# Vector engine self-ordering: the step-counter helper and all its call sites

A Trainium2 kernel in raw Bass, reviewed for correctness before it was run.

## The reference

~~~python
import jax, jax.numpy as jnp
from jax import lax
import numpy as np
D_MODEL = 1024
BATCH = 1
SEQ = 1024
DEPTH = 1
MIX_WIDTH = D_MODEL
POOL_WINDOWS = (2, 4, 8, 16)
N_POOL_GROUPS = 4
POOL_WIDTH = D_MODEL // 4
POOL_GROUP = POOL_WIDTH // N_POOL_GROUPS
CONV_WIDTH = D_MODEL // 4
CONV_HEADS = 4
CONV_K = 3
HEAD_DIM = 64
N_Q_HEADS = (D_MODEL // 2) // HEAD_DIM
N_KV_HEADS = 2
GQA_GROUP = N_Q_HEADS // N_KV_HEADS
Q_WIDTH = N_Q_HEADS * HEAD_DIM
KV_WIDTH = N_KV_HEADS * HEAD_DIM
WINDOW = 128
BLOCK = 128
IN_SIZES = (POOL_WIDTH, CONV_WIDTH, CONV_WIDTH, CONV_WIDTH, Q_WIDTH, KV_WIDTH, KV_WIDTH)
IN_WIDTH = POOL_WIDTH + 3 * CONV_WIDTH + Q_WIDTH + 2 * KV_WIDTH
D_FF = 2816
EPS = 1e-6
NEG_INF = -1e30
kernel_name = "hybrid_pool_conv_swa_sink_block"
def rms_norm(x, g):
    xf = x.astype(jnp.float32)
    y = xf * lax.rsqrt(jnp.mean(xf * xf, axis=-1, keepdims=True) + EPS)
    return (y * g.astype(jnp.float32)).astype(x.dtype)
def causal_dwconv(u, w):
    k = w.shape[0]
    s = u.shape[1]
    up = jnp.pad(u, ((0, 0), (k - 1, 0), (0, 0)))
    y = up[:, 0:s, :] * w[0]
    for j in range(1, k):
        y = y + up[:, j:j + s, :] * w[j]
    return y
def pool_mixer(u, w_grp, scale):
    bn, s, _ = u.shape
    uf = u.astype(jnp.float32)
    cs = jnp.pad(jnp.cumsum(uf, axis=1), ((0, 0), (1, 0), (0, 0)))
    cnt_base = jnp.arange(1, s + 1, dtype=jnp.int32)
    outs = []
    for g, w in enumerate(POOL_WINDOWS):
        c = cs[:, :, g * POOL_GROUP:(g + 1) * POOL_GROUP]
        lagged = jnp.pad(c, ((0, 0), (w - 1, 0), (0, 0)))[:, :s, :]
        cnt = jnp.minimum(cnt_base, w).astype(jnp.float32)
        mean = (c[:, 1:, :] - lagged) / cnt[None, :, None]
        outs.append(mean - uf[:, :, g * POOL_GROUP:(g + 1) * POOL_GROUP])
    d = jnp.stack(outs, axis=2)
    y = jnp.einsum('bsgc,gcd->bsgd', d, w_grp.astype(jnp.float32)).reshape(bn, s, POOL_WIDTH)
    return (y * scale.astype(jnp.float32)).astype(u.dtype)
def swa_sink_attention(q, k, v, sinks):
    bn, s, _ = q.shape
    nb = s // BLOCK
    qb = q.reshape(bn, nb, BLOCK, N_KV_HEADS, GQA_GROUP, HEAD_DIM)
    kb = k.reshape(bn, nb, BLOCK, N_KV_HEADS, HEAD_DIM)
    vb = v.reshape(bn, nb, BLOCK, N_KV_HEADS, HEAD_DIM)
    pad = ((0, 0), (1, 0), (0, 0), (0, 0), (0, 0))
    kk = jnp.concatenate([jnp.pad(kb, pad)[:, :nb], kb], axis=2)
    vv = jnp.concatenate([jnp.pad(vb, pad)[:, :nb], vb], axis=2)
    scores = jnp.einsum('bnqhgd,bnkhd->bnhgqk', qb, kk,
                        preferred_element_type=jnp.float32) * (HEAD_DIM ** -0.5)
    blk = jnp.arange(nb, dtype=jnp.int32)[:, None, None] * BLOCK
    qpos = blk + jnp.arange(BLOCK, dtype=jnp.int32)[None, :, None]
    kpos = blk - BLOCK + jnp.arange(2 * BLOCK, dtype=jnp.int32)[None, None, :]
    diff = qpos - kpos
    mask = (diff >= 0) & (diff < WINDOW) & (kpos >= 0)
    scores = jnp.where(mask[None, :, None, None, :, :], scores, NEG_INF)
    sink = jnp.broadcast_to(
        sinks.astype(jnp.float32).reshape(1, 1, N_KV_HEADS, GQA_GROUP, 1, 1),
        scores.shape[:-1] + (1,))
    probs = jax.nn.softmax(jnp.concatenate([scores, sink], axis=-1), axis=-1)[..., :2 * BLOCK]
    out = jnp.einsum('bnhgqk,bnkhd->bnqhgd', probs.astype(vv.dtype), vv)
    return out.reshape(bn, s, Q_WIDTH)
def setup_inputs(seed: int = 0) -> dict:
    key = jax.random.key(seed)
    ks = jax.random.split(key, 16)
    f32 = jnp.float32
    def nrm(k, shape, scale):
        return jax.random.normal(k, shape, f32) * scale
    def gain(k, width):
        return 1.0 + 0.1 * jax.random.normal(k, (DEPTH, width), f32)
    return {
        "x": nrm(ks[0], (BATCH, SEQ, D_MODEL), 1.0),
        "norm_mix_pre": gain(ks[1], D_MODEL),
        "w_in": nrm(ks[2], (DEPTH, D_MODEL, IN_WIDTH), D_MODEL ** -0.5),
        "pool_w": nrm(ks[3], (DEPTH, N_POOL_GROUPS, POOL_GROUP, POOL_GROUP), POOL_GROUP ** -0.5),
        "pool_scale": gain(ks[4], POOL_WIDTH),
        "conv_w": nrm(ks[5], (DEPTH, CONV_K, CONV_WIDTH), CONV_K ** -0.5),
        "attn_sinks": nrm(ks[6], (DEPTH, N_Q_HEADS), 0.5),
        "w_o": nrm(ks[7], (DEPTH, MIX_WIDTH, D_MODEL), MIX_WIDTH ** -0.5),
        "norm_mix_post": gain(ks[8], D_MODEL),
        "norm_ffn_pre": gain(ks[9], D_MODEL),
        "ffn_w_up": nrm(ks[10], (DEPTH, D_MODEL, 2 * D_FF), D_MODEL ** -0.5),
        "ffn_conv_w": nrm(ks[11], (DEPTH, CONV_K, 2 * D_FF), CONV_K ** -0.5),
        "ffn_conv_b": nrm(ks[12], (DEPTH, 2 * D_FF), 0.02),
        "ffn_w_down": nrm(ks[13], (DEPTH, D_FF, D_MODEL), D_FF ** -0.5),
        "norm_ffn_post": gain(ks[14], D_MODEL),
    }
def reference(x, norm_mix_pre, w_in, pool_w, pool_scale, conv_w, attn_sinks, w_o,
              norm_mix_post, norm_ffn_pre, ffn_w_up, ffn_conv_w, ffn_conv_b, ffn_w_down,
              norm_ffn_post):
    offsets = []
    acc = 0
    for sz in IN_SIZES[:-1]:
        acc += sz
        offsets.append(acc)
    for l in range(DEPTH):
        h = rms_norm(x, norm_mix_pre[l])
        proj = jnp.einsum('bsd,de->bse', h, w_in[l])
        u_pool, g_b, g_c, u_conv, q, k, v = jnp.split(proj, offsets, axis=-1)
        y_pool = pool_mixer(u_pool, pool_w[l], pool_scale[l])
        y_conv = g_b * causal_dwconv(g_c * u_conv, conv_w[l])
        y_attn = swa_sink_attention(q, k, v, attn_sinks[l])
        mix = jnp.einsum('bse,ed->bsd', jnp.concatenate([y_pool, y_conv, y_attn], axis=-1), w_o[l])
        x = x + rms_norm(mix, norm_mix_post[l])
        h = rms_norm(x, norm_ffn_pre[l])
        up = causal_dwconv(jnp.einsum('bsd,df->bsf', h, ffn_w_up[l]), ffn_conv_w[l]) + ffn_conv_b[l]
        gate, val = jnp.split(up, 2, axis=-1)
        ff = jnp.einsum('bsf,fd->bsd', jax.nn.silu(gate) * val, ffn_w_down[l])
        x = x + rms_norm(ff, norm_ffn_post[l])
    return x
_drawn_inputs = setup_inputs
def setup_inputs(seed=0):
    import zlib
    import numpy as np
    out = dict(_drawn_inputs(seed))
    spreads = {}
    factors = {'attn_sinks': 8.0, 'ffn_conv_b': 3.532}
    for name, (base, spread) in spreads.items():
        noise = np.random.default_rng([zlib.crc32(name.encode()), seed]).standard_normal(out[name].shape)
        drawn = base * np.exp(spread * noise) if base else spread * noise
        out[name] = __import__('jax').numpy.asarray(drawn.astype(out[name].dtype))
    for name, factor in factors.items():
        out[name] = (out[name] * factor).astype(out[name].dtype)
    return out
~~~

## The kernel before

This version passed the check below.

Parts that the change does not touch are left out, as marked.

~~~python
from contextlib import ExitStack
import concourse.bass as bass
import numpy as np
from concourse import mybir
F32 = mybir.dt.float32
F32R = mybir.dt.float32r
U32 = mybir.dt.uint32
ALU = mybir.AluOpType
ACT = mybir.ActivationFunctionType
AX = mybir.AxisListType
P = 128
SEQ = 1024
DM = 1024
KD = DM // P
NT = SEQ // P
HALF = 512
IN_W = 1792
NIN = IN_W // P
DFF = 2816
NF = DFF // P
HD = 64
NH = 8
EPS = 1e-6
QK_SCALE = HD ** -0.5
NEG = -1e30
PAD = 16
POOL_WINDOWS = (2, 4, 8, 16)
RAW = 4
SPLIT = 2
# ... lines 30 to 32 left out
IN_ORDER = (12, 13, 8, 9, 10, 11, 0, 1, 4, 6, 2, 5, 7, 3)
UNITS = 2 * NT
TAIL = 4
def build(nc, consts, x, norm_mix_pre, w_in, pool_w, pool_scale, conv_w, attn_sinks, w_o,
          norm_mix_post, norm_ffn_pre, ffn_w_up, ffn_conv_w, ffn_conv_b, ffn_w_down,
          norm_ffn_post, out):
    x2_dram = nc.dram_tensor("x2_dram", (SEQ, DM), F32, kind="Internal").ap()
# ... lines 40 to 42 left out
    NC = consts.shape[1]
    ctx = ExitStack()
    with ctx:
        def alloc(stack, name, shape, dt=F32):
            return stack.enter_context(nc.sbuf_tensor(name, shape, dt))
        def sem(name):
            return ctx.enter_context(nc.semaphore(name))
# ... lines 50 to 58 left out
        meansq = alloc(ctx, "meansq", [P, 32])
        rstd = alloc(ctx, "rstd", [P, 32])
        power = alloc(ctx, "power", [P, 1])
        small = alloc(ctx, "small", [P, 2, 6, 4])
        gain_a = alloc(ctx, "gain_a", [P, DM])
        h1 = ExitStack()
        qT = alloc(h1, "qT", [P, 4, SEQ])
        kT = alloc(h1, "kT", [P, 2, SEQ])
        v_tok = alloc(h1, "v_tok", [P, NT, P])
        pool_mat = alloc(h1, "pool_mat", [P, 2, P])
# ... lines 69 to 80 left out
        w_tail_lo = alloc(h3, "w_tail_lo", [P, TAIL, DM], F32R)
        ob = alloc(h3, "ob", [P, 2, DM])
        x2f = alloc(h3, "x2f", [P, 2, DM])
        h3.close()
# ... lines 85 to 102 left out
        pt_prev = alloc(xb_, "pt_prev", [P, 4, P])
        pool_u = alloc(xb_, "pool_u", [P, PAD + SEQ])
        sum_a = alloc(xb_, "sum_a", [P, PAD + SEQ])
        sum_b = alloc(xb_, "sum_b", [P, PAD + SEQ])
        pool_d = alloc(xb_, "pool_d", [P, 2, SEQ])
        gate_y = alloc(xb_, "gate_y", [P, SEQ])
        conv_in = alloc(xb_, "conv_in", [P, SEQ])
        xb_.close()
        xc = ExitStack()
# ... lines 112 to 119 left out
        x2_ = ExitStack()
        act_raw = alloc(x2_, "act_raw", [P, NF, SEQ])
        yg = alloc(x2_, "yg", [P, 2, SEQ])
        ahi = alloc(x2_, "ahi", [P, 2, HALF], F32R)
        alo = alloc(x2_, "alo", [P, 2, HALF], F32R)
        x2_.close()
        v_chan = pool_d[:, 1, :]
        ps = ctx.enter_context(nc.psum_tensor("ps", [P, 8, HALF], F32))
# ... lines 128 to 132 left out
        prev_ok = cst[:, 3 * P:4 * P]
        inv_cnt = cst[:, 4 * P:4 * P + 2 * PAD].rearrange("p (i c) -> p i c", i=2)
        inv_w = cst[:, 4 * P + 2 * PAD:4 * P + 2 * PAD + 2]
        def pool_sc(i):
            return par_a[:, 4 * NF + i:4 * NF + i + 1]
        def conv_tap(j, c):
            at = 4 * NF + 2 + 2 * j + c
            return par_a[:, at:at + 1]
        def ffn_tap(j, f):
            return par_b[:, bass.ds(f, 1)] if j == 2 else par_a[:, bass.ds(2 * NF * j + f, 1)]
        def ffn_bias(f):
# ... lines 144 to 176 left out
        s_masked = sem("scores_masked")
        negmax = sem("negmax_ready")
        expd = sem("exp_done")
        p_norm = sem("probs_normed")
        p_turned = sem("probs_transposed")
        p_masked = sem("probs_masked")
        pv_done = sem("pv_done")
        pv_out = sem("pv_copied")
        pads = sem("pads_zeroed")
        pool_in = sem("pool_u_ready")
        pool_ready = sem("pool_d_ready")
        pool_out = sem("pool_out_ready")
        gate_in = sem("g_c_ready")
        conv_v = sem("conv_in_ready")
        conv_y = sem("conv_y_started")
        mix_conv = sem("mix_conv_ready")
        mix_rounded = sem("mix_rounded")
        mix_split = sem("mix_split")
        wo_done = sem("wo_done")
        wo_norm = sem("wo_normed")
        x2_ready = sem("x2_ready")
        up_done = sem("up_done")
        yg_started = sem("gate_started")
        yv_started = sem("value_started")
        silu_done = sem("silu_done")
        up_freed = sem("up_convolved")
        act_ready = sem("act_ready")
        a_rounded = sem("act_rounded")
        a_split = sem("act_split")
        down_tok = sem("down_token_tiles")
        tail_done = sem("down_tail_done")
        ff_act = sem("ff_copied_by_scalar")
        ff_dve = sem("ff_copied_by_vector")
        final = sem("out_tile_ready")
        dve_step = sem("dve_step")
        block = ctx.enter_context(nc.Block())
        class Steps:
            def __init__(self, eng, signal):
                self.eng, self.signal, self.n = eng, signal, 0
            def after(self, instruction):
                instruction.then_inc(self.signal, 1)
                self.n = self.n + 1
                self.eng.wait_ge(self.signal, self.n)
        use_of = [n + (n > 2) for n in range(NIN)]
        POOL_USE = NIN + 1
        taken = [(k_ready, 1), (v_ready, 1), (q_act, 1), (vt_ready, 1), (q_act, 2), (q_dve, 1),
                 (q_act, 3), (pool_in, 1), (pool_in, 2), (gate_in, 1), (conv_v, 1),
                 (mix_conv, 1), (gate_in, 2), (conv_v, 2), (mix_conv, 2), (pool_out, 1),
                 (pool_out, 2)]
        def turn_banks(i):
            return (4 + 2 * (i % 2) if i < NT else 2 + 4 * (i % 2)), 2
        def wo_bank(t):
            return 4 * (t % 2)
        score_view = banks(4).rearrange("p (i w j) -> p i w j", w=2, j=P)
        NQ = 6
        @block.sync
        def _(sp):
            def buffer_free(n):
                if not isinstance(n, int) or n >= RAW:
                    sp.wait_ge(w_split, n - RAW + 1)
            def load_in(n):
                c = IN_ORDER[n]
                buffer_free(n)
                sp.dma_start(wraw[:, n % RAW, :].rearrange("p (k c) -> p k c", k=KD),
                             w_in_v[:, :, c * P:(c + 1) * P]).then_inc(landed[n % RAW], 16)
            def load_wo(k):
                n = W_O0 + k
                buffer_free(n)
                sp.dma_start(wraw[:, n % RAW, :], w_o[0, k * P:(k + 1) * P, :])\
                  .then_inc(landed[n % RAW], 16)
            def load_up(n, slot, pair, val):
                buffer_free(n)
                sp.dma_start(wraw[:, slot, :].rearrange("p (k c) -> p k c", k=KD),
                             w_up_v[:, :, bass.ds(pair * P + val * DFF, P)])\
                  .then_inc(landed[slot], 16)
            def load_down(n, slot, k):
                buffer_free(n)
                sp.dma_start(wraw[:, slot, :], ffn_w_down[0, bass.ds(k * P, P), :])\
                  .then_inc(landed[slot], 16)
            def load_x(t):
                if t >= 3:
# ... lines 258 to 311 left out
            with sp.Fori(0, 4) as it:
                load_down(d1 + NQ + 4 * it, (d1 + NQ) % RAW, NQ + 4 * it)
                sp.wait_ge(final, it + 1)
                sp.dma_start(out_d[bass.ds(it * P, P), :], ob[:, 0, :]).then_inc(out_saved[0], 16)
                sp.dma_start(x2f[:, 0, :], x2_dram[bass.ds(it * P + P, P), :])\
                  .then_inc(x2_in[0], 16)
                for j in range(1, 4):
                    load_down(d1 + NQ + 4 * it + j, (d1 + NQ + j) % RAW, NQ + 4 * it + j)
            for t in range(4, NT):
# ... lines 321 to 325 left out
                sp.wait_ge(final, t + 1)
                sp.dma_start(out_d[t * P:(t + 1) * P, :], ob[:, t % 2, :])\
                  .then_inc(out_saved[t % 2], 16)
            sp.wait_ge(out_saved[0], 16 * 6)
            sp.wait_ge(out_saved[1], 16 * 2)
        @block.gpsimd
        def _(pool):
# ... lines 333 to 340 left out
            def root(i, seen):
# ... lines 342 to 344 left out
                pool.wait_ge(ms_ready, seen)
                pool.tensor_tensor(rstd[:, i:i + 1], meansq[:, i:i + 1], power[:, :], ALU.pow)\
                    .then_inc(rstd_ready, 1)
            for i in range(NT):
                root(i, i + 1)
            pool.wait_ge(ht_split, NT)
            for buf in (pool_u, sum_a, sum_b):
                pool.memset(buf[:, 0:PAD], 0.0).then_inc(pads, 1)
            for i in range(NT, 3 * NT):
                root(i, i + 1)
# ... lines 355 to 359 left out
        def _(act):
# ... lines 361 to 371 left out
            act.dma_start(sinks[:, :], attn_sinks.broadcast_to([P, NH])).then_inc(consts_in, 16)
            def round_weight(base, q, hi, slot):
                n = base + RAW * q
                act.wait_ge(landed[base % RAW], 16 * (base // RAW + 1 + q))
                act.activation(hi[:, slot, :], wraw[:, base % RAW, :], ACT.Copy)\
                   .then_inc(w_rounded, 1)
            def round_ring(n):
# ... lines 379 to 401 left out
            def take(m):
                act.wait_ge(proj_done, m + 1)
                return banks(2 * (m % 2))
            src = take(0)
            for kv in range(2):
                last = act.activation(kT[0:HD, kv, :], src[kv * HD:(kv + 1) * HD, :], ACT.Copy)
            last.then_inc(k_half, 1)
            round_ring(2)
# ... lines 410 to 421 left out
            def exps(u):
# ... lines 423 to 425 left out
                for i in range(4):
                    act.activation(prob[:, u % 2, i, :], s_sb[:, u % 2, i, :], ACT.Exp,
                                   bias=small[:, u % 2, 1, i:i + 1], scale=QK_SCALE,
                                   accum_out=small[:, u % 2, 3, i:i + 1])
                act.activation(small[:, u % 2, 4, :], small[:, u % 2, 2, :], ACT.Exp)\
                   .then_inc(expd, 1)
            def copy_attended(u):
# ... lines 433 to 436 left out
            def evacuate(s):
                if s < 2:
                    if s == 0:
                        act.wait_ge(pads, 3)
                    else:
                        act.wait_ge(pool_ready, 1)
                    act.activation(pool_u[:, PAD:], take(7 + s), ACT.Copy).then_inc(pool_in, 1)
                elif s % 3 == 2:
                    if s == 5:
# ... lines 446 to 487 left out
            for t in range(NT):
                src = wo_bank(t)
                act.wait_ge(wo_done, t + 1)
                if t >= 2:
                    act.wait_ge(x2_saved[t % 2], 16 * (t // 2))
                act.activation(x2b[:, t % 2, :], banks(src), ACT.Square,
                               accum_out=sumsq[:, NT + 2 * t:NT + 2 * t + 1]).then_inc(squared, 1)
                if t + 2 < NT:
# ... lines 496 to 505 left out
            def up_step(q, j, first=False):
# ... lines 507 to 512 left out
                act.activation(yg[:, j, :], banks(4 * j), ACT.Identity, bias=ffn_bias(pair),
                               scale=ffn_tap(2, pair)).then_inc(yg_started, 1)
                act.wait_ge(up_done, 2 * pair + 2)
                round_weight(base + 1, q, whi, 1)
                act.activation(act_raw[:, bass.ds(pair, 1), :].rearrange("p o c -> p (o c)"),
                               banks(4 * j + 2), ACT.Identity, bias=ffn_bias(pair + NF),
                               scale=ffn_tap(2, pair + NF)).then_inc(yv_started, 1)
                act.wait_ge(up_freed, 2 * pair + 1)
                act.activation(yg[:, j, :], yg[:, j, :], ACT.Silu).then_inc(silu_done, 1)
# ... lines 522 to 528 left out
            def act_part(k, half):
                return act_raw[:, bass.ds(k, 1), half * HALF:(half + 1) * HALF]\
                    .rearrange("p o c -> p (o c)")
            def round_act(k, half, hi, slot):
                if half == 0:
                    act.wait_ge(act_ready, k + 1)
                act.activation(hi[:, slot, :], act_part(k, half), ACT.Copy).then_inc(a_rounded, 1)
            def down_step(base, q, k, half):
                act.wait_ge(down_tok, 4 * (base - DOWN0 + RAW * q - 1))
                round_weight(base, q, whi, base % 2)
                round_act(k, half, ahi, base % 2)
            round_act(0, 0, ahi, 0)
            round_act(1, 0, ahi, 1)
            with act.Fori(0, (NF - 2) // 4) as it:
                for j in range(4):
                    down_step(DOWN0 + 2 + j, it, 2 + 4 * it + j, 0)
            d1 = DOWN0 + NF
            down_step(d1, 0, 0, 1)
            for t in (0, 2):
                act.wait_ge(down_tok, 4 * (NF - 1) + t + 1)
                act.activation(ff[:, t, :], banks(2 * t), ACT.Copy).then_inc(ff_act, 1)
            down_step(d1 + 1, 0, 1, 1)
            act.wait_ge(ff_dve, 2)
            act.wait_ge(ff_act, 2)
            with act.Fori(0, 4) as it:
                for j in range(4):
                    down_step(d1 + 2 + j, it, 2 + 4 * it + j, 1)
                    if j == 0:
                        act.activation(ob[:, 0, :], ff[:, bass.ds(it, 1), :]
                                       .rearrange("p o c -> p (o c)"), ACT.Square,
                                       accum_out=sumsq[:, 3 * NT:3 * NT + 1]).then_inc(squared, 1)
                act.wait_ge(out_saved[0], 16 * it + 16)
            for j in range(TAIL):
                round_weight(d1 + NF - TAIL + j, 0, w_tail_hi, j)
                round_act(NF - TAIL + j, 1, a_tail_hi, j)
            for t in range(4):
                act.wait_ge(tail_done, t + 1)
                if t == 2:
                    act.wait_ge(out_saved[0], 16 * 5)
                if t == 3:
                    act.wait_ge(out_saved[1], 16)
                act.activation(ob[:, t % 2, :], banks(2 * t), ACT.Square,
                               accum_out=sumsq[:, 3 * NT + 4 + t:3 * NT + 5 + t])\
                   .then_inc(squared, 1)
        @block.vector
        def _(dve):
            own = Steps(dve, dve_step)
            def low_weight(base, q, hi, lo, slot):
                n = base + RAW * q
                dve.wait_ge(w_rounded, n + 1)
                dve.tensor_tensor(lo[:, slot, :], wraw[:, base % RAW, :], hi[:, slot, :],
                                  ALU.subtract).then_inc(w_split, 1)
            def low_ring(n):
                r = n if n < W_O0 else n - KD
                low_weight(n, 0, whi, wlo, r % SPLIT)
            def norm_x(t):
                if t == 0:
                    dve.wait_ge(gain_in, 16)
                dve.wait_ge(rstd_ready, t + 1)
                dve.scalar_tensor_tensor(hrow_a[:, t % 2, :], xin[:, t % 3, :], rstd[:, t:t + 1],
                                         gain_a[:, :], ALU.mult, ALU.mult)\
                   .then_inc(hrow_ready, 1)
            def low_h(i, hi, lo):
                dve.wait_ge(ht_rounded, i + 1)
                flat = "p k c -> p (k c)"
                dve.tensor_tensor(lo[:, i % NT, :, :].rearrange(flat), banks(*turn_banks(i)),
                                  hi[:, i % NT, :, :].rearrange(flat), ALU.subtract)\
                   .then_inc(ht_split, 1)
            for i in range(NT + 2):
                if i == 3:
                    low_ring(0)
                if i == 5:
                    low_ring(1)
                if i < NT:
                    norm_x(i)
                if i == 1:
                    dve.wait_ge(consts_in, 16 * 7)
                    dve.tensor_scalar(neg_sinks[:, :], sinks[:, :], -1.0, None, ALU.mult)\
                       .then_inc(par_ok, 1)
                if i == 4:
                    dve.wait_ge(par_turned, 1)
                    dve.tensor_copy(par_a[:, :], ps[:, 0, 0:4 * NF + 8]).then_inc(par_ok, 1)
                    dve.tensor_copy(par_b[:, :], ps[:, 1, 0:4 * NF]).then_inc(par_ok, 1)
                if i >= 2:
                    low_h(i - 2, hhi, hlo)
            def take(m):
                dve.wait_ge(proj_done, m + 1)
                return banks(2 * (m % 2))
            dve.wait_ge(par_ok, 3)
            dve.wait_ge(set_, 3)
            dve.wait_ge(k_half, 1)
            src = take(0)
            for kv in range(2):
                last = dve.tensor_copy(kT[HD:P, kv, :], src[kv * HD:(kv + 1) * HD, :])
            last.then_inc(k_ready, 1)
            low_ring(2)
            low_ring(3)
            low_ring(4)
            dve.tensor_copy(v_tok[:, :, :].rearrange("p b c -> p (b c)"), take(3))\
               .then_inc(vt_ready, 1)
            low_ring(5)
            dve.tensor_copy(qT[:, 2, :], take(5)).then_inc(q_dve, 1)
            low_ring(6)
            sink_view = [x[:, :].rearrange("p (v g e) -> p v e g", v=2, g=2)
                         for x in (sinks, neg_sinks)]
            def quad(u, row):
                return small[:, u % 2, row, :].rearrange("p (e g) -> p e g", e=2)
            def over_keys(x):
                return x.rearrange("p (h o) -> p h o", o=1).broadcast_to([P, 4, P])
            def over_heads(x):
                return x.rearrange("p (o j) -> p o j", o=1).broadcast_to([P, 4, P])
            def mask_scores(u):
                b, kv = u // 2, u % 2
                s = s_sb[:, u % 2, :, :]
                dve.wait_ge(s_copied, u + 1)
                dve.copy_predicated(s, over_heads(free_gt.bitcast(U32)),
                                    score_view[:, :, 0, :] if b else over_heads(neg_big[:, :]))\
                   .then_inc(s_masked, 1)
                dve.wait_ge(s_masked, u + 1)
                own.after(dve.reduce_max(small[:, u % 2, 0, :], s, AX.X))
                own.after(dve.scalar_tensor_tensor(quad(u, 1), quad(u, 0), -QK_SCALE,
                                                   sink_view[1][:, kv], ALU.mult, ALU.min))
                dve.tensor_tensor(quad(u, 2), quad(u, 1), sink_view[0][:, kv], ALU.add)\
                   .then_inc(negmax, 1)
            def norm_probs(u):
                dve.wait_ge(expd, u + 1)
                own.after(dve.tensor_tensor(small[:, u % 2, 5, :], small[:, u % 2, 3, :],
                                            small[:, u % 2, 4, :], ALU.add))
                own.after(dve.reciprocal(small[:, u % 2, 0, :], small[:, u % 2, 5, :]))
                p = prob[:, u % 2, :, :]
                dve.tensor_tensor(p, p, over_keys(small[:, u % 2, 0, :]), ALU.mult)\
                   .then_inc(p_norm, 1)
            def mask_probs(u):
                dve.wait_ge(p_turned, u + 1)
                if u >= 1:
                    dve.wait_ge(pv_done, u)
                turned_p = ps[:, 6, :].rearrange("p (h q) -> p h q", h=4)
                last = dve.tensor_tensor(pt_cur[:, :, :], turned_p, over_heads(cur_ok), ALU.mult)
                if u >= 2:
                    last = dve.tensor_tensor(pt_prev[:, :, :], turned_p, over_heads(prev_ok),
                                             ALU.mult)
                last.then_inc(p_masked, 1)
            def trailing_sum(dst, src, by, rows=slice(0, P)):
                own.after(dve.tensor_tensor(dst[rows, PAD:], src[rows, PAD:],
                                            src[rows, PAD - by:PAD + SEQ - by], ALU.add))
            def pool_sums(i):
                dve.wait_ge(pool_in, i + 1)
                upper = slice(HD, P)
                if i == 0:
                    dve.wait_ge(pads, 3)
                    trailing_sum(sum_a, pool_u, 1)
                    trailing_sum(sum_b, sum_a, 2, upper)
                else:
                    trailing_sum(sum_a, pool_u, 1)
                    trailing_sum(sum_b, sum_a, 2)
                    trailing_sum(sum_a, sum_b, 4)
                    trailing_sum(sum_b, sum_a, 8, upper)
            def pool_means(i):
                halves = ((sum_a, slice(0, HD)), (sum_b, slice(HD, P)))
                for total, rows in halves:
                    ins = dve.scalar_tensor_tensor(
                        pool_d[rows, i, PAD:], total[rows, 2 * PAD:], inv_w[rows, i:i + 1],
                        pool_u[rows, 2 * PAD:], ALU.mult, ALU.subtract)
                for total, rows in halves:
                    ins = dve.tensor_tensor(pool_d[rows, i, 0:PAD], total[rows, PAD:2 * PAD],
                                            inv_cnt[rows, i, :], ALU.mult)
                own.after(ins)
                dve.tensor_tensor(pool_d[:, i, 0:PAD], pool_d[:, i, 0:PAD],
                                  pool_u[:, PAD:2 * PAD], ALU.subtract).then_inc(pool_ready, 1)
            def conv_step(s):
                c = (s - 2) // 3
                if s % 3 == 0:
                    dve.wait_ge(gate_in, c + 1)
                    dve.tensor_tensor(conv_in[:, :], take(7 + s), gate_y[:, :], ALU.mult)\
                       .then_inc(conv_v, 1)
                if s % 3 == 1:
                    src = take(7 + s).rearrange("p (t c) -> p t c", t=NT)
                    dve.tensor_tensor(mix[:, :, 2 + c, :], src,
                                      gate_y[:, :].rearrange("p (t c) -> p t c", t=NT), ALU.mult)\
                       .then_inc(mix_conv, 1)
            def conv_taps(c):
                dve.wait_ge(conv_y, c + 1)
                for j, by in ((1, 1), (0, 2)):
                    own.after(dve.scalar_tensor_tensor(
                        gate_y[:, by:], conv_in[:, :SEQ - by], conv_tap(j, c), gate_y[:, by:],
                        ALU.mult, ALU.add))
            def mixer_work(u):
                s = u // 2 - 1
                if u % 2 == 0 and s >= 0:
                    if s < 2:
                        pool_sums(s)
                    else:
                        conv_step(s)
                if u % 2 == 1 and s >= 0:
                    if s < 2:
                        pool_means(s)
                    elif s % 3 == 0:
                        conv_taps((s - 2) // 3)
            for u in range(UNITS):
                mask_scores(u)
                if u >= 1:
                    mask_probs(u - 1)
                if u % 2 == 0 and u // 2 + 7 < NIN:
                    low_ring(u // 2 + 7)
                mixer_work(u)
                norm_probs(u)
            def low_wo(k):
                low_weight(W_O0 + k, 0, wo_hi, wo_lo, k)
            def low_mix(t):
                dve.wait_ge(mix_rounded, t + 1)
                dve.tensor_tensor(mlo[:, t % 2, :, :], mix[:, t, :, :], mhi[:, t % 2, :, :],
                                  ALU.subtract).then_inc(mix_split, 1)
            mixer_work(UNITS)
            mask_probs(UNITS - 1)
            low_wo(0)
            low_wo(1)
            low_mix(0)
            for k in range(2, KD):
                low_wo(k)
            low_mix(1)
            dve.wait_ge(gains_mix_in, 32)
            for t in range(NT):
                rows = x2b[:, t % 2, :]
                i = NT + 2 * t
                dve.wait_ge(rstd_ready, i + 1)
                dve.scalar_tensor_tensor(rows, banks(wo_bank(t)), rstd[:, i:i + 1], gain_a[:, :],
                                         ALU.mult, ALU.mult).then_inc(wo_norm, 1)
                dve.wait_ge(wo_norm, t + 1)
                dve.wait_ge(xres_in, 16 * (t + 1))
                dve.tensor_tensor(rows, rows, xres[:, :], ALU.add).then_inc(x2_ready, 1)
                if t + 2 < NT:
                    low_mix(t + 2)
                if t >= 1:
                    low_h(NT + t - 1, h2hi, h2lo)
                dve.wait_ge(rstd_ready, i + 2)
                dve.scalar_tensor_tensor(hrow_c[:, :], rows, rstd[:, i + 1:i + 2], gain_b[:, :],
                                         ALU.mult, ALU.mult).then_inc(hrow_ready, 1)
                if t in (4, 5):
                    low_ring(UP0 + t - 4)
            low_h(2 * NT - 1, h2hi, h2lo)
            def add_taps(y, src, f):
                own.after(dve.scalar_tensor_tensor(y[:, 1:], src[:, :SEQ - 1], ffn_tap(1, f),
                                                   y[:, 1:], ALU.mult, ALU.add))
                dve.scalar_tensor_tensor(y[:, 2:], src[:, :SEQ - 2], ffn_tap(0, f), y[:, 2:],
                                         ALU.mult, ALU.add).then_inc(up_freed, 1)
            def up_step(q, j):
                pair = 2 * q + j
                base = UP0 + 2 + 2 * j
                low_weight(base, q, whi, wlo, 0)
                dve.wait_ge(yg_started, pair + 1)
                add_taps(yg[:, j, :], banks(4 * j), pair)
                low_weight(base + 1, q, whi, wlo, 1)
                dve.wait_ge(yv_started, pair + 1)
                value = act_raw[:, bass.ds(pair, 1), :].rearrange("p o c -> p (o c)")
                add_taps(value, banks(4 * j + 2), pair + NF)
                dve.wait_ge(up_freed, 2 * pair + 2)
                dve.wait_ge(silu_done, pair + 1)
                dve.tensor_tensor(value, yg[:, j, :], value, ALU.mult).then_inc(act_ready, 1)
            up_step(0, 0)
            up_step(0, 1)
            start = own.n
            with dve.Fori(0, NF // 2 - 1) as it:
                own.n = start + 4 * it
                for j in range(2):
                    up_step(it + 1, j)
            own.n = start + 4 * (NF // 2 - 1)
            def low_act(k, kk, half, hi, lo, slot):
                dve.wait_ge(a_rounded, kk + 1)
                dve.tensor_tensor(lo[:, slot, :],
                                  act_raw[:, bass.ds(k, 1), half * HALF:(half + 1) * HALF]
                                  .rearrange("p o c -> p (o c)"), hi[:, slot, :], ALU.subtract)\
                   .then_inc(a_split, 1)
            def down_step(base, q, k, half):
                low_weight(base, q, whi, wlo, base % 2)
                low_act(k, base - DOWN0 + RAW * q, half, ahi, alo, base % 2)
            low_act(0, 0, 0, ahi, alo, 0)
            low_act(1, 1, 0, ahi, alo, 1)
            with dve.Fori(0, (NF - 2) // 4) as it:
                for j in range(4):
                    down_step(DOWN0 + 2 + j, it, 2 + 4 * it + j, 0)
            d1 = DOWN0 + NF
            down_step(d1, 0, 0, 1)
            for t in (1, 3):
                dve.wait_ge(down_tok, 4 * (NF - 1) + t + 1)
                dve.tensor_copy(ff[:, t, :], banks(2 * t)).then_inc(ff_dve, 1)
            down_step(d1 + 1, 0, 1, 1)
            def finish(src, col, seen, slot, x2_seen):
                dve.wait_ge(rstd_ready, seen)
                own.after(dve.scalar_tensor_tensor(ob[:, slot, :], src, rstd[:, col:col + 1],
                                                   gain_a[:, :], ALU.mult, ALU.mult))
                dve.wait_ge(x2_in[slot], x2_seen)
                dve.tensor_tensor(ob[:, slot, :], ob[:, slot, :], x2f[:, slot, :], ALU.add)\
                   .then_inc(final, 1)
            dve.wait_ge(gain_out_in, 16)
            dve.wait_ge(ff_act, 2)
            dve.wait_ge(ff_dve, 2)
            start = own.n
            with dve.Fori(0, 4) as it:
                own.n = start + it
                for j in range(4):
                    down_step(d1 + 2 + j, it, 2 + 4 * it + j, 1)
                    if j == 0:
                        finish(ff[:, bass.ds(it, 1), :].rearrange("p o c -> p (o c)"),
                               3 * NT, 3 * NT + 1 + it, 0, 16 * it + 16)
                dve.wait_ge(out_saved[0], 16 * it + 16)
            own.n = start + 4
            for j in range(TAIL):
                low_weight(d1 + NF - TAIL + j, 0, w_tail_hi, w_tail_lo, j)
                low_act(NF - TAIL + j, 2 * NF - TAIL + j, 1, a_tail_hi, a_tail_lo, j)
            for t in range(4):
                i = 3 * NT + 4 + t
                finish(banks(2 * t), i, i + 1, t % 2, (80, 16, 96, 32)[t])
        @block.tensor
        def _(pe):
            def product(acc, w_hi, w_lo, x_hi, x_lo, first, last, looped=False):
                pe.matmul(acc, w_hi, x_hi, start=first, stop=False, skip_group_check=looped)
                pe.matmul(acc, w_hi, x_lo, start=False, stop=False, skip_group_check=looped)
                return pe.matmul(acc, w_lo, x_hi, start=False, stop=last,
                                 skip_group_check=looped)
            def turn(i, rows):
                pe.wait_ge(hrow_ready, i + 1)
                b, _ = turn_banks(i)
                for k in range(KD):
                    last = pe.transpose(ps[:, b + k // 4, (k % 4) * P:(k % 4 + 1) * P],
                                        rows[:, k * P:(k + 1) * P], ident)
                last.then_inc(turned, 1)
            def turn_x(t):
                if t >= 2:
                    pe.wait_ge(ht_split, t - 1)
                turn(t, hrow_a[:, t % 2, :])
            def channels(acc_bank, slot, hi, lo, c, ks=range(KD)):
                acc = ps[:, acc_bank, :].rearrange("p (t c) -> p t c", t=4)
                for k in ks:
                    w = slice(k * P, (k + 1) * P)
                    last = product(acc, whi[:, slot, w], wlo[:, slot, w],
                                   hi[:, 4 * c:4 * c + 4, k, :], lo[:, 4 * c:4 * c + 4, k, :],
                                   k == 0, k == KD - 1)
                return last
            def project(m, n, c, ks=range(KD)):
                return channels(2 * (m % 2) + c, n % SPLIT, hhi, hlo, c, ks)
            pe.wait_ge(consts_in, 16 * 7)
            pe.transpose(ps[:, 0, 0:4 * NF + 8], par_rows[0:4 * NF + 8, 0, :],
# ... lines 871 to 906 left out
            def score(u):
# ... lines 908 to 917 left out
                for g in range(2):
                    for e in range(2):
                        rows = slice(e * HD, (e + 1) * HD)
                        at = g * 2 * P + (first - b + 1) * P
                        last = pe.matmul(ps[:, 4 + e, at:(g + 1) * 2 * P],
                                         qT[rows, 2 * kv + g, b * P:(b + 1) * P],
                                         kT[rows, kv, first * P:(b + 1) * P],
                                         start=True, stop=True)
                last.then_inc(scored, 1)
# ... lines 927 to 1023 left out
            with pe.Fori(0, NF // 2 - 1) as it:
                for j in range(4):
# ... lines 1026 to 1028 left out
                    up(j, 1).then_inc(up_done, 1)
            def down(t, slot, a_hi, a_lo, w_hi, w_lo, first, last_k):
                tok = slice(t * P, (t + 1) * P)
                for c in range(2):
                    cols = slice(c * HALF, (c + 1) * HALF)
                    last = product(ps[:, 2 * t + c, :], a_hi[:, slot, tok], a_lo[:, slot, tok],
                                   w_hi[:, slot, cols], w_lo[:, slot, cols], first, last_k, True)
                return last
            def down_ring(t, k, first=False, last_k=False):
# ... lines 1038 to 1071 left out
_INS = ["x", "norm_mix_pre", "w_in", "pool_w", "pool_scale", "conv_w", "attn_sinks", "w_o",
        "norm_mix_post", "norm_ffn_pre", "ffn_w_up", "ffn_conv_w", "ffn_conv_b", "ffn_w_down",
        "norm_ffn_post"]
def shape_constants():
    at = np.arange(P)
    count = np.zeros((P, 2, PAD), np.float32)
    window = np.zeros((P, 2), np.float32)
    for g, w in enumerate(POOL_WINDOWS):
        rows = slice(HD * (g % 2), HD * (g % 2 + 1))
        count[rows, g // 2] = 1.0 / np.minimum(np.arange(1, PAD + 1), w)
        window[rows, g // 2] = 1.0 / w
    return np.ascontiguousarray(np.concatenate(
        [np.eye(P), at[None, :] > at[:, None], at[None, :] >= at[:, None],
         at[None, :] < at[:, None], count.reshape(P, -1), window], axis=1).astype(np.float32))
def kernel(**inputs):
# ... lines 1087 to 1091 left out
    args = [nc.dram_tensor(name, a.shape, F32, kind="ExternalInput").ap()
            for name, a in arrays.items()]
    out = nc.dram_tensor("out_0", (1, SEQ, DM), F32, kind="ExternalOutput").ap()
# ... lines 1095 to 1098 left out
~~~

## The change

The Vector engine's own read-after-write ordering, an increment of `dve_step` followed by a wait on the same count, moves from a general `Steps` class into a closure local to the Vector block. The count is kept in a one-element list, `steps`, so that `finish_step` can advance it and two of the rolled loops can rebase it on their loop variable. Every use in the softmax, pooling, convolution, FFN-tap and final-norm code goes over to the new helper. The emitted instruction stream is meant to stay the same.

~~~diff
--- before.py
+++ after.py
@@ -209,15 +209,8 @@
         ff_dve = sem("ff_copied_by_vector")
         final = sem("out_tile_ready")
         dve_step = sem("dve_step")
         block = ctx.enter_context(nc.Block())
-        class Steps:
-            def __init__(self, eng, signal):
-                self.eng, self.signal, self.n = eng, signal, 0
-            def after(self, instruction):
-                instruction.then_inc(self.signal, 1)
-                self.n = self.n + 1
-                self.eng.wait_ge(self.signal, self.n)
         use_of = [n + (n > 2) for n in range(NIN)]
         POOL_USE = NIN + 1
         taken = [(k_ready, 1), (v_ready, 1), (q_act, 1), (vt_ready, 1), (q_act, 2), (q_dve, 1),
                  (q_act, 3), (pool_in, 1), (pool_in, 2), (gate_in, 1), (conv_v, 1),
@@ -571,9 +564,13 @@
                                accum_out=sumsq[:, 3 * NT + 4 + t:3 * NT + 5 + t])\
                    .then_inc(squared, 1)
         @block.vector
         def _(dve):
-            own = Steps(dve, dve_step)
+            steps = [0]
+            def finish_step(instruction):
+                instruction.then_inc(dve_step, 1)
+                steps[0] = steps[0] + 1
+                dve.wait_ge(dve_step, steps[0])
             def low_weight(base, q, hi, lo, slot):
                 n = base + RAW * q
                 dve.wait_ge(w_rounded, n + 1)
                 dve.tensor_tensor(lo[:, slot, :], wraw[:, base % RAW, :], hi[:, slot, :],
@@ -644,18 +641,18 @@
                 dve.copy_predicated(s, over_heads(free_gt.bitcast(U32)),
                                     score_view[:, :, 0, :] if b else over_heads(neg_big[:, :]))\
                    .then_inc(s_masked, 1)
                 dve.wait_ge(s_masked, u + 1)
-                own.after(dve.reduce_max(small[:, u % 2, 0, :], s, AX.X))
-                own.after(dve.scalar_tensor_tensor(quad(u, 1), quad(u, 0), -QK_SCALE,
+                finish_step(dve.reduce_max(small[:, u % 2, 0, :], s, AX.X))
+                finish_step(dve.scalar_tensor_tensor(quad(u, 1), quad(u, 0), -QK_SCALE,
                                                    sink_view[1][:, kv], ALU.mult, ALU.min))
                 dve.tensor_tensor(quad(u, 2), quad(u, 1), sink_view[0][:, kv], ALU.add)\
                    .then_inc(negmax, 1)
             def norm_probs(u):
                 dve.wait_ge(expd, u + 1)
-                own.after(dve.tensor_tensor(small[:, u % 2, 5, :], small[:, u % 2, 3, :],
+                finish_step(dve.tensor_tensor(small[:, u % 2, 5, :], small[:, u % 2, 3, :],
                                             small[:, u % 2, 4, :], ALU.add))
-                own.after(dve.reciprocal(small[:, u % 2, 0, :], small[:, u % 2, 5, :]))
+                finish_step(dve.reciprocal(small[:, u % 2, 0, :], small[:, u % 2, 5, :]))
                 p = prob[:, u % 2, :, :]
                 dve.tensor_tensor(p, p, over_keys(small[:, u % 2, 0, :]), ALU.mult)\
                    .then_inc(p_norm, 1)
             def mask_probs(u):
@@ -668,9 +665,9 @@
                     last = dve.tensor_tensor(pt_prev[:, :, :], turned_p, over_heads(prev_ok),
                                              ALU.mult)
                 last.then_inc(p_masked, 1)
             def trailing_sum(dst, src, by, rows=slice(0, P)):
-                own.after(dve.tensor_tensor(dst[rows, PAD:], src[rows, PAD:],
+                finish_step(dve.tensor_tensor(dst[rows, PAD:], src[rows, PAD:],
                                             src[rows, PAD - by:PAD + SEQ - by], ALU.add))
             def pool_sums(i):
                 dve.wait_ge(pool_in, i + 1)
                 upper = slice(HD, P)
@@ -691,9 +688,9 @@
                         pool_u[rows, 2 * PAD:], ALU.mult, ALU.subtract)
                 for total, rows in halves:
                     ins = dve.tensor_tensor(pool_d[rows, i, 0:PAD], total[rows, PAD:2 * PAD],
                                             inv_cnt[rows, i, :], ALU.mult)
-                own.after(ins)
+                finish_step(ins)
                 dve.tensor_tensor(pool_d[:, i, 0:PAD], pool_d[:, i, 0:PAD],
                                   pool_u[:, PAD:2 * PAD], ALU.subtract).then_inc(pool_ready, 1)
             def conv_step(s):
                 c = (s - 2) // 3
@@ -708,9 +705,9 @@
                        .then_inc(mix_conv, 1)
             def conv_taps(c):
                 dve.wait_ge(conv_y, c + 1)
                 for j, by in ((1, 1), (0, 2)):
-                    own.after(dve.scalar_tensor_tensor(
+                    finish_step(dve.scalar_tensor_tensor(
                         gate_y[:, by:], conv_in[:, :SEQ - by], conv_tap(j, c), gate_y[:, by:],
                         ALU.mult, ALU.add))
             def mixer_work(u):
                 s = u // 2 - 1
@@ -766,9 +763,9 @@
                 if t in (4, 5):
                     low_ring(UP0 + t - 4)
             low_h(2 * NT - 1, h2hi, h2lo)
             def add_taps(y, src, f):
-                own.after(dve.scalar_tensor_tensor(y[:, 1:], src[:, :SEQ - 1], ffn_tap(1, f),
+                finish_step(dve.scalar_tensor_tensor(y[:, 1:], src[:, :SEQ - 1], ffn_tap(1, f),
                                                    y[:, 1:], ALU.mult, ALU.add))
                 dve.scalar_tensor_tensor(y[:, 2:], src[:, :SEQ - 2], ffn_tap(0, f), y[:, 2:],
                                          ALU.mult, ALU.add).then_inc(up_freed, 1)
             def up_step(q, j):
@@ -785,14 +782,14 @@
                 dve.wait_ge(silu_done, pair + 1)
                 dve.tensor_tensor(value, yg[:, j, :], value, ALU.mult).then_inc(act_ready, 1)
             up_step(0, 0)
             up_step(0, 1)
-            start = own.n
+            start = steps[0]
             with dve.Fori(0, NF // 2 - 1) as it:
-                own.n = start + 4 * it
+                steps[0] = start + 4 * it
                 for j in range(2):
                     up_step(it + 1, j)
-            own.n = start + 4 * (NF // 2 - 1)
+            steps[0] = start + 4 * (NF // 2 - 1)
             def low_act(k, kk, half, hi, lo, slot):
                 dve.wait_ge(a_rounded, kk + 1)
                 dve.tensor_tensor(lo[:, slot, :],
                                   act_raw[:, bass.ds(k, 1), half * HALF:(half + 1) * HALF]
@@ -813,26 +810,26 @@
                 dve.tensor_copy(ff[:, t, :], banks(2 * t)).then_inc(ff_dve, 1)
             down_step(d1 + 1, 0, 1, 1)
             def finish(src, col, seen, slot, x2_seen):
                 dve.wait_ge(rstd_ready, seen)
-                own.after(dve.scalar_tensor_tensor(ob[:, slot, :], src, rstd[:, col:col + 1],
+                finish_step(dve.scalar_tensor_tensor(ob[:, slot, :], src, rstd[:, col:col + 1],
                                                    gain_a[:, :], ALU.mult, ALU.mult))
                 dve.wait_ge(x2_in[slot], x2_seen)
                 dve.tensor_tensor(ob[:, slot, :], ob[:, slot, :], x2f[:, slot, :], ALU.add)\
                    .then_inc(final, 1)
             dve.wait_ge(gain_out_in, 16)
             dve.wait_ge(ff_act, 2)
             dve.wait_ge(ff_dve, 2)
-            start = own.n
+            start = steps[0]
             with dve.Fori(0, 4) as it:
-                own.n = start + it
+                steps[0] = start + it
                 for j in range(4):
                     down_step(d1 + 2 + j, it, 2 + 4 * it + j, 1)
                     if j == 0:
                         finish(ff[:, bass.ds(it, 1), :].rearrange("p o c -> p (o c)"),
                                3 * NT, 3 * NT + 1 + it, 0, 16 * it + 16)
                 dve.wait_ge(out_saved[0], 16 * it + 16)
-            own.n = start + 4
+            steps[0] = start + 4
             for j in range(TAIL):
                 low_weight(d1 + NF - TAIL + j, 0, w_tail_hi, w_tail_lo, j)
                 low_act(NF - TAIL + j, 2 * NF - TAIL + j, 1, a_tail_hi, a_tail_lo, j)
             for t in range(4):
~~~

## The check

The check is the build for the chip, then a run in the instruction-level simulator with its race detector on. The run must end, and the outputs must be finite and agree with the reference within bounds. The ways it can end:

A. it passes
B. a data race: two accesses to the same memory (SBUF, PSUM or DRAM) that nothing orders, a PSUM bank conflict among them
C. a semaphore race: a wait that different increments can meet, or an increment or clear that is not ordered with a wait and can change what the wait sees
D. deadlock or hang: instructions wait on each other for ever, whether the build finds the cycle, the simulator stops, or the run times out
E. NaN or inf turns up in an output or on the way
F. wrong values: finite, but they differ from the reference by more than the check allows
G. a read of memory that was never written or still holds another tile's data, or an access out of bounds
H. the build refuses the kernel: no space, an operand or instruction that the hardware rules do not allow, or a check of the builder such as low-precision accumulation
I. the chip stops the program with an error

## The review, before the run

**Helper semantics.** The old `after` did `instruction.then_inc(self.signal, 1)`, advanced the count, then `self.eng.wait_ge(self.signal, self.n)`. The new `finish_step` does `instruction.then_inc(dve_step, 1)`, `steps[0] = steps[0] + 1`, `dve.wait_ge(dve_step, steps[0])`. The order, engine, semaphore and starting value 0 are the same. Item assignment on a list needs no `nonlocal`. Python evaluates the argument first, so the instruction is emitted before the wait, as before.

**Completeness of the rename.** The Vector block is shown whole.
- `own.after` stood at two sites in `mask_scores` and two in `norm_probs`.
- It stood at one site each in `trailing_sum`, `pool_means`, `conv_taps`, `add_taps` and `finish`.
- `own.n` stood in the two `start` reads, two in-loop rebases and two post-loop resets.

The diff covers each of these. No other name `steps` or `finish_step` exists in the block, and `finish` is a different function.

**Counts on `dve_step`.**
- The 16 units give 4 steps each, so 64.
- `pool_sums` adds 2 + 4, `pool_means` adds 1 + 1, and `conv_taps` runs at u = 9 and u = 15 for 2 + 2. The total is 76.
- `up_step(0, 0)` and `up_step(0, 1)` each call `add_taps` twice, which gives 80, so `start` is 80.
- The loop has `NF // 2 - 1` = 10 trips of 4 increments. Trip `it` waits for 81 + 4·it through 84 + 4·it, and the last wait is 120. The reset `start + 4 * (NF // 2 - 1)` is also 120.
- The output loop calls `finish` once per trip, waiting for 121 to 124, and `steps[0] = start + 4` gives 124. The four tail calls wait for 125 to 128.

Every wait equals the number of increments issued so far. None can be unmeetable or met early.

**Loop variables.** `steps[0] = start + 4 * it` stores a loop expression, to which `finish_step` adds 1, exactly as `own.n` did. Both loops are followed by a reset to a plain integer, so no loop expression escapes its loop.

**Semaphore race.** In the shown code only the Vector block increments or waits on `dve_step`, and each increment is followed at once by a wait on that same count. Two increments cannot be outstanding together.

**Data hazards on one engine.** The Trainium skill's VectorE page says that the pipeline drain does not make a same-engine read-after-write safe, so each wait matters. All survive at the same places:
- `reduce_max` into `quad(u, 0)`, then `quad(u, 1)`;
- the sum into row 5 and the reciprocal into row 0 of `small`;
- the chained `sum_a`/`sum_b` passes;
- the pair of taps on `gate_y`, and the FFN taps on `y`;
- the scaled row in `ob` before `x2f` is added.

In `pool_means` only the last of the four instructions carries the increment, as in the version that passed.

**Everything else.** Buffers, PSUM banks, DMA counts, weight-ring slots, shapes, dtypes and numerics are untouched. Allocation is unchanged because the class held no chip memory and `dve_step` was already declared.

**Least trusted place.** This is the deletion of `class Steps` from the outer scope. It sat where any engine block could use it, and parts of the Scalar, GpSimd and Tensor blocks are not shown. A leftover use there would be a `NameError` at build. The visible code of those blocks signals with named semaphores such as `ms_ready`, `squared` and `a_rounded`. The only step semaphore in the visible list is `dve_step`, and the only visible construction was `Steps(dve, dve_step)`. A hidden use is unlikely.

The continuation lines sit inside open parentheses, so the uneven alignment has no effect.

Chances: A 96%, B 0.5%, C 0.5%, D 0.7%, E 0.2%, F 0.5%, G 0.2%, H 1.2%, I 0.2%.

Forecast: A

## The result

The version passed the check.

## Why

The change replaces one Python helper with another and leaves the emitted instructions as they were. The earlier version passed, so the question is whether any emitted wait, increment or count differs.

**The helper.** The old `after` attached the increment, added one to the count, then emitted the wait. The new body is `instruction.then_inc(dve_step, 1)`, `steps[0] = steps[0] + 1`, `dve.wait_ge(dve_step, steps[0])`, in that order. The list matters: a plain integer `steps` assigned inside the closure without `nonlocal` would have raised an error at build.

**Straight-line counts.** The 16 units issue 64 steps. Pooling adds 6 for the sums and 2 for the means, and `conv_taps` adds 4, which makes 76. The first two `up_step` calls add 4, so `start` is 80. Each wait asks for exactly the number of increments issued so far.

**The FFN loop.** The body is built once and run for 10 trips, so the count must be an expression in `it`. The line `steps[0] = start + 4 * it` gives waits of 81 to 84 on the first trip and 117 to 120 on the last. Had it read `start + it`, the second trip would have waited for 82 to 85 with 84 already reached. All four waits could then have passed before the instructions they guard had finished.

**Leaving the loops.** `steps[0] = start + 4 * (NF // 2 - 1)` restores the plain integer 120, and `steps[0] = start + 4` restores 124 after the output loop. Without these lines a loop expression would have been carried into later code. The four tail calls of `finish` then wait for 125 to 128.

**The dependent pairs.** The Trainium skill's VectorE page says that the pipeline drain does not make a same-engine read-after-write safe. The groups that the helper orders are these:
- the maximum, the value computed from it and the sum that reads that value in `mask_scores`;
- the sum, the reciprocal and the product in `norm_probs`;
- the chained window sums on `sum_a` and `sum_b`;
- the first `PAD` columns of `pool_d` and the subtraction from them in `pool_means`;
- the taps on `gate_y` and on `y`;
- the scaled row in `ob` before `x2f` is added.

Each keeps its call to the helper. A site turned into a bare instruction would have lost both its increment and its wait. That pair would have been unordered. At a site used only outside the rolled loops, later waits would still have matched their counts. With the call in `add_taps` gone, the reset after the FFN loop would still have added 40, and `finish` would have waited for a count never reached.

**The removed class.** `Steps` stood in a scope that every engine block could use. The build completed, so no code that ran during the build needed it.

**What the evidence does not settle.** The slips above are reasoned from the code and were not run. No run with a helper call left out is shown, so the need for each single wait is not measured here. The result is given only as a pass, with no margin against the bounds.

## On a chip

A simulator pass does not by itself show timing-dependent behaviour on silicon, and no chip run is shown. By the Trainium skill's VectorE page, a Vector instruction that read what the one just before it wrote, with no semaphore between them, gave stale reads in the cases measured on trn2. The code keeps a semaphore wait at every place where the earlier version had one through this helper.

## The review in hindsight

The review was right, and the deciding step was the count on `dve_step`: 76 after the mixer, 80 at `start`, 120 after the ten trips, 124 and 128 at the end. Together with the site-by-site comparison of `own.after` and `own.n` against the diff, this shows that the emitted waits are unchanged.

It named the deletion of `class Steps` from the shared scope as the least trusted place. That was the one suspicion that the visible lines could only make unlikely, and the completed build settled it. No real flaw stands out.

## What to carry to other kernels

When a helper that both signals and waits is rewritten, check that its order of increment, count and wait is unchanged, and match every old call site to a new one. For a count kept in Python across a rolled loop, work out the waits on the first and last trip, and check that the count returns to a plain number after the loop. Keep the wait between dependent instructions on the Vector engine, because its pipeline drain does not make the later read safe.
